# Second-half projection steps moved to PSUM banks 4 and 5, with the memory-norm transposes and the SSM-norm statistics rescheduled across the attention-output and SSM-output steps

A Trainium2 kernel in raw Bass, reviewed for correctness before it was run.

## The reference

~~~python
import jax, jax.numpy as jnp
from jax import lax
import numpy as np
D_MODEL = 1024
BATCH = 1
SEQ = 256
DEPTH = 1
SSM_EXPAND = 2
SSM_D_INNER = SSM_EXPAND * D_MODEL
SSM_HEAD_DIM = 64
SSM_HEADS = SSM_D_INNER // SSM_HEAD_DIM
SSM_GROUPS = 4
SSM_STATE = 128
SSM_CONV = 4
SSM_CHUNK = 128
SSM_CONV_DIM = SSM_D_INNER + 2 * SSM_GROUPS * SSM_STATE
ATT_HEADS = 16
ATT_HEAD_DIM = 64
ATT_WIDTH = ATT_HEADS * ATT_HEAD_DIM
IDX_HEADS = 8
IDX_HEAD_DIM = 64
TOPK_MAX = 256
Q_BLOCK = 128
NEG_INF = -1e30
MEM_LEN = 256
X_HEADS = 4
X_HEAD_DIM = D_MODEL // X_HEADS
MOE_GROUPS = 4
MOE_EXPERTS_PER_GROUP = 8
MOE_EXPERTS = MOE_GROUPS * MOE_EXPERTS_PER_GROUP
MOE_TOPK = 2
MOE_HIDDEN = 512
EPS = 1e-6
IN_SPLIT_SIZES = (SSM_D_INNER, SSM_CONV_DIM, SSM_HEADS,
                  ATT_WIDTH, ATT_HEAD_DIM, ATT_HEAD_DIM,
                  IDX_HEADS * IDX_HEAD_DIM, IDX_HEAD_DIM, IDX_HEADS,
                  D_MODEL, D_MODEL)
D_IN_PROJ = sum(IN_SPLIT_SIZES)
kernel_name = "hybrid_ssd_dsa_hmoe_block"
def _split_points():
    pts, acc = [], 0
    for s in IN_SPLIT_SIZES[:-1]:
        acc += s
        pts.append(acc)
    return pts
def rms_norm(x, g):
    xf = x.astype(jnp.float32)
    y = xf * lax.rsqrt(jnp.mean(xf * xf, axis=-1, keepdims=True) + EPS)
    return (y * g.astype(jnp.float32)).astype(x.dtype)
def causal_dwconv(x, w, bias):
    k = w.shape[1]
    xp = jnp.pad(x, ((0, 0), (k - 1, 0), (0, 0)))
    rhs = jnp.transpose(w)[:, None, :].astype(x.dtype)
    y = lax.conv_general_dilated(xp, rhs, window_strides=(1,), padding='VALID',
                                 dimension_numbers=('NWC', 'WIO', 'NWC'),
                                 feature_group_count=x.shape[-1])
    return y + bias.astype(x.dtype)
def ssd_chunked(xh, dt, a, bm, cm):
    b, l, h, p = xh.shape
    g, n = bm.shape[2], bm.shape[3]
    kh = h // g
    c = l // SSM_CHUNK
    q = SSM_CHUNK
    x = xh.reshape(b, c, q, g, kh, p)
    dt = dt.reshape(b, c, q, g, kh)
    bc = bm.reshape(b, c, q, g, n)
    cc = cm.reshape(b, c, q, g, n)
    a_cs = jnp.cumsum(dt * a.reshape(g, kh), axis=2)
    xdt = x * dt[..., None]
    seg = a_cs[:, :, :, None] - a_cs[:, :, None, :]
    causal = jnp.tril(jnp.ones((q, q), dtype=bool))[:, :, None, None]
    lmat = jnp.exp(jnp.where(causal, seg, -jnp.inf))
    cb = jnp.einsum('bctgn,bcsgn->bctsg', cc, bc)
    y_diag = jnp.einsum('bctsg,bctsgk,bcsgkp->bctgkp', cb, lmat, xdt)
    decay_states = jnp.exp(a_cs[:, :, -1:] - a_cs)
    states = jnp.einsum('bcsgn,bcsgk,bcsgkp->bcgkpn', bc, decay_states, xdt)
    chunk_decay = jnp.exp(a_cs[:, :, -1])
    def step(hprev, inp):
        st, dec = inp
        return hprev * dec[..., None, None] + st, hprev
    h0 = jnp.zeros((b, g, kh, p, n), jnp.float32)
    _, states_in = lax.scan(step, h0, (jnp.moveaxis(states, 1, 0), jnp.moveaxis(chunk_decay, 1, 0)))
    states_in = jnp.moveaxis(states_in, 0, 1)
    y_off = jnp.einsum('bctgn,bcgkpn,bctgk->bctgkp', cc, states_in, jnp.exp(a_cs))
    return (y_diag + y_off).reshape(b, l, h, p)
def ssm_branch(z, xbc, dt_raw, conv_w, conv_b, dt_bias, a_log, d_skip, ssm_norm):
    b, l, _ = z.shape
    xbc = jax.nn.silu(causal_dwconv(xbc, conv_w, conv_b))
    xs, bm, cm = jnp.split(xbc, [SSM_D_INNER, SSM_D_INNER + SSM_GROUPS * SSM_STATE], axis=-1)
    xh = xs.reshape(b, l, SSM_HEADS, SSM_HEAD_DIM).astype(jnp.float32)
    bm = bm.reshape(b, l, SSM_GROUPS, SSM_STATE).astype(jnp.float32)
    cm = cm.reshape(b, l, SSM_GROUPS, SSM_STATE).astype(jnp.float32)
    dt = jax.nn.softplus(dt_raw.astype(jnp.float32) + dt_bias.astype(jnp.float32))
    a = -jnp.exp(a_log.astype(jnp.float32))
    y = ssd_chunked(xh, dt, a, bm, cm) + d_skip.astype(jnp.float32)[:, None] * xh
    y = y.reshape(b, l, SSM_D_INNER).astype(z.dtype)
    return rms_norm(y * jax.nn.silu(z), ssm_norm)
def dsa_branch(q, k, v, qi, ki, wi):
    b, l, _ = q.shape
    topk = min(TOPK_MAX, l // 4)
    nb = l // Q_BLOCK
    q = q.reshape(b, nb, Q_BLOCK, ATT_HEADS, ATT_HEAD_DIM)
    qi = qi.reshape(b, nb, Q_BLOCK, IDX_HEADS, IDX_HEAD_DIM).astype(jnp.float32)
    wi = wi.reshape(b, nb, Q_BLOCK, IDX_HEADS).astype(jnp.float32) * (IDX_HEADS ** -0.5 * IDX_HEAD_DIM ** -0.5)
    kif = ki.astype(jnp.float32)
    slopes = jnp.exp2(-8.0 * jnp.arange(1, ATT_HEADS + 1, dtype=jnp.float32) / ATT_HEADS)
    spos = jnp.arange(l)
    gather = jax.vmap(lambda arr, ix: arr[ix])
    def block(args):
        blk, qb, qib, wib = args
        tpos = blk * Q_BLOCK + jnp.arange(Q_BLOCK)
        rel = jax.nn.relu(jnp.einsum('bthd,bsd->bths', qib, kif))
        iscore = jnp.einsum('bths,bth->bts', rel, wib)
        iscore = jnp.where(spos[None, None, :] <= tpos[None, :, None], iscore, NEG_INF)
        _, idx = lax.top_k(iscore, topk)
        ksel = gather(k, idx)
        vsel = gather(v, idx)
        s = jnp.einsum('bthd,btkd->bthk', qb, ksel).astype(jnp.float32) * (ATT_HEAD_DIM ** -0.5)
        dist = (tpos[None, :, None] - idx).astype(jnp.float32)
        s = s - slopes[:, None] * dist[:, :, None, :]
        valid = (idx <= tpos[None, :, None])[:, :, None, :]
        s = jnp.where(valid, s, -jnp.inf)
        p = jax.nn.softmax(s, axis=-1).astype(v.dtype)
        return jnp.einsum('bthk,btkd->bthd', p, vsel)
    xs = (jnp.arange(nb), jnp.moveaxis(q, 1, 0), jnp.moveaxis(qi, 1, 0), jnp.moveaxis(wi, 1, 0))
    o = lax.map(block, xs)
    return jnp.moveaxis(o, 0, 1).reshape(b, l, ATT_WIDTH)
def cross_attention(hn, mn, w_xq, w_xkv, w_xo):
    b, l, _ = hn.shape
    m = mn.shape[1]
    q = (hn @ w_xq).reshape(b, l, X_HEADS, X_HEAD_DIM)
    kv = (mn @ w_xkv).reshape(b, m, 2, X_HEADS, X_HEAD_DIM)
    k, v = kv[:, :, 0], kv[:, :, 1]
    s = jnp.einsum('blhd,bmhd->bhlm', q, k).astype(jnp.float32) * (X_HEAD_DIM ** -0.5)
    p = jax.nn.softmax(s, axis=-1).astype(v.dtype)
    o = jnp.einsum('bhlm,bmhd->blhd', p, v).reshape(b, l, D_MODEL)
    return o @ w_xo
def hierarchical_moe(hn, w_rg, b_rg, w_re, b_re, w_e_gate, w_e_up, w_e_down):
    b, l, d = hn.shape
    t = hn.reshape(b * l, d)
    glog = (t @ w_rg).astype(jnp.float32) + b_rg.astype(jnp.float32)
    gprob = jax.nn.softmax(glog, axis=-1)
    g_sel = jnp.argmax(gprob, axis=-1)
    pg = jnp.max(gprob, axis=-1)
    elog = ((t @ w_re).astype(jnp.float32) + b_re.astype(jnp.float32)).reshape(-1, MOE_GROUPS, MOE_EXPERTS_PER_GROUP)
    elog_g = jnp.take_along_axis(elog, g_sel[:, None, None], axis=1)[:, 0, :]
    eprob = jax.nn.softmax(elog_g, axis=-1)
    topv, topi = lax.top_k(eprob, MOE_TOPK)
    wts = pg[:, None] * topv / jnp.sum(topv, axis=-1, keepdims=True)
    gid = g_sel[:, None] * MOE_EXPERTS_PER_GROUP + topi
    comb = jnp.sum(jax.nn.one_hot(gid, MOE_EXPERTS, dtype=jnp.float32) * wts[..., None], axis=1).astype(t.dtype)
    out = jnp.zeros_like(t)
    for e in range(MOE_EXPERTS):
        hid = jax.nn.silu(t @ w_e_gate[e]) * (t @ w_e_up[e])
        out = out + comb[:, e:e + 1] * (hid @ w_e_down[e])
    return out.reshape(b, l, d)
def hybrid_layer(x, mem, norm_mix, w_in, conv_w, conv_b, dt_bias, a_log, d_skip, ssm_norm,
                 w_ssm_out, w_att_out, w_mix_out, norm_x, norm_mem, w_xq, w_xkv, w_xo,
                 norm_moe, w_rg, b_rg, w_re, b_re, w_e_gate, w_e_up, w_e_down):
    u = rms_norm(x, norm_mix)
    proj = u @ w_in
    z, xbc, dt_raw, q, k, v, qi, ki, wi, g_ssm, g_att = jnp.split(proj, _split_points(), axis=-1)
    y_ssm = ssm_branch(z, xbc, dt_raw, conv_w, conv_b, dt_bias, a_log, d_skip, ssm_norm) @ w_ssm_out
    y_att = dsa_branch(q, k, v, qi, ki, wi) @ w_att_out
    mix = jax.nn.sigmoid(g_ssm) * y_ssm + jax.nn.sigmoid(g_att) * y_att
    x = x + mix @ w_mix_out
    x = x + cross_attention(rms_norm(x, norm_x), rms_norm(mem, norm_mem), w_xq, w_xkv, w_xo)
    x = x + hierarchical_moe(rms_norm(x, norm_moe), w_rg, b_rg, w_re, b_re, w_e_gate, w_e_up, w_e_down)
    return x
def setup_inputs(seed: int = 0) -> dict:
    key = jax.random.key(seed)
    ks = jax.random.split(key, 32)
    f32 = jnp.float32
    L = DEPTH
    def w(k, shape, fan_in):
        return jax.random.normal(k, shape, f32) * (fan_in ** -0.5)
    def gain(k, shape):
        return 1.0 + 0.02 * jax.random.normal(k, shape, f32)
    def small(k, shape, s=0.01):
        return s * jax.random.normal(k, shape, f32)
    u = jax.random.uniform(ks[7], (L, SSM_HEADS), f32)
    dt0 = jnp.exp(u * (np.log(0.1) - np.log(0.001)) + np.log(0.001)).astype(f32)
    dt_bias = dt0 + jnp.log(-jnp.expm1(-dt0))
    return {
        "x": jax.random.normal(ks[0], (BATCH, SEQ, D_MODEL), f32),
        "mem": jax.random.normal(ks[1], (BATCH, MEM_LEN, D_MODEL), f32),
        "norm_mix": gain(ks[2], (L, D_MODEL)),
        "w_in": w(ks[3], (L, D_MODEL, D_IN_PROJ), D_MODEL),
        "conv_w": w(ks[4], (L, SSM_CONV_DIM, SSM_CONV), SSM_CONV),
        "conv_b": small(ks[5], (L, SSM_CONV_DIM), 0.02),
        "dt_bias": dt_bias,
        "a_log": jnp.log(jax.random.uniform(ks[8], (L, SSM_HEADS), f32, 1.0, 16.0)),
        "d_skip": gain(ks[9], (L, SSM_HEADS)),
        "ssm_norm": gain(ks[10], (L, SSM_D_INNER)),
        "w_ssm_out": w(ks[11], (L, SSM_D_INNER, D_MODEL), SSM_D_INNER),
        "w_att_out": w(ks[12], (L, ATT_WIDTH, D_MODEL), ATT_WIDTH),
        "w_mix_out": w(ks[13], (L, D_MODEL, D_MODEL), D_MODEL),
        "norm_x": gain(ks[14], (L, D_MODEL)),
        "norm_mem": gain(ks[15], (L, D_MODEL)),
        "w_xq": w(ks[16], (L, D_MODEL, D_MODEL), D_MODEL),
        "w_xkv": w(ks[17], (L, D_MODEL, 2 * D_MODEL), D_MODEL),
        "w_xo": w(ks[18], (L, D_MODEL, D_MODEL), D_MODEL),
        "norm_moe": gain(ks[19], (L, D_MODEL)),
        "w_rg": w(ks[20], (L, D_MODEL, MOE_GROUPS), D_MODEL),
        "b_rg": small(ks[21], (L, MOE_GROUPS)),
        "w_re": w(ks[22], (L, D_MODEL, MOE_EXPERTS), D_MODEL),
        "b_re": small(ks[23], (L, MOE_EXPERTS)),
        "w_e_gate": w(ks[24], (L, MOE_EXPERTS, D_MODEL, MOE_HIDDEN), D_MODEL),
        "w_e_up": w(ks[25], (L, MOE_EXPERTS, D_MODEL, MOE_HIDDEN), D_MODEL),
        "w_e_down": w(ks[26], (L, MOE_EXPERTS, MOE_HIDDEN, D_MODEL), MOE_HIDDEN),
        "norm_final": gain(ks[27], (D_MODEL,)),
    }
def reference(x, mem, norm_mix, w_in, conv_w, conv_b, dt_bias, a_log, d_skip, ssm_norm,
              w_ssm_out, w_att_out, w_mix_out, norm_x, norm_mem, w_xq, w_xkv, w_xo,
              norm_moe, w_rg, b_rg, w_re, b_re, w_e_gate, w_e_up, w_e_down, norm_final):
    h = x
    for i in range(DEPTH):
        h = hybrid_layer(h, mem, norm_mix[i], w_in[i], conv_w[i], conv_b[i], dt_bias[i], a_log[i],
                         d_skip[i], ssm_norm[i], w_ssm_out[i], w_att_out[i], w_mix_out[i],
                         norm_x[i], norm_mem[i], w_xq[i], w_xkv[i], w_xo[i], norm_moe[i],
                         w_rg[i], b_rg[i], w_re[i], b_re[i], w_e_gate[i], w_e_up[i], w_e_down[i])
    return rms_norm(h, norm_final)
_drawn_inputs = setup_inputs
def setup_inputs(seed=0):
    import zlib
    import numpy as np
    out = dict(_drawn_inputs(seed))
    spreads = {}
    factors = {'d_skip': 3.249,
     'ssm_norm': 2.702,
     'norm_x': 8.0,
     'norm_mem': 4.717,
     'b_rg': 54.096,
     'b_re': 29.76,
     'norm_final': 9.703,
     'norm_moe': 7.197}
    for name, (base, spread) in spreads.items():
        noise = np.random.default_rng([zlib.crc32(name.encode()), seed]).standard_normal(out[name].shape)
        drawn = base * np.exp(spread * noise) if base else spread * noise
        out[name] = __import__('jax').numpy.asarray(drawn.astype(out[name].dtype))
    for name, factor in factors.items():
        out[name] = (out[name] * factor).astype(out[name].dtype)
    return out
~~~

## The kernel before

This version passed the check below.

Parts that the change does not touch are left out, as marked.

~~~python
import concourse.bass as bass
from concourse import mybir
from contextlib import ExitStack
F32 = mybir.dt.float32
F32R = mybir.dt.float32r
I32 = mybir.dt.int32
ACT = mybir.ActivationFunctionType
ALU = mybir.AluOpType
AXX = mybir.AxisListType.X
P = 128
SEQ, D = 256, 1024
NT = SEQ // P
KT = D // P
EPS = 1e-6
D_INNER, N_STATE, N_GROUPS, SSM_HEADS, HEAD = 2048, 128, 4, 32, 64
CONV_K = 4
ATT_HEADS, IDX_HEADS, TOPK = 16, 8, 64
X_HEADS = 4
EXPERTS, GROUPS, PER_GROUP, HID = 32, 4, 8, 512
CAP = 64
PAIRS = EXPERTS // 2
MAX_PASSES = SEQ // CAP
NEG = -1e30
TAKEN = -3e38
UNIT = 2048
RING = 5
HI_RING = 3
N_PRM = 14
MOE_RING = 9
MOE_GROUPS = 6 * PAIRS
LOOPED = 12 * (PAIRS // 2 - 1)
C_Z, C_XS, C_B, C_C = 0, 2048, 4096, 4608
C_DT, C_Q, C_K, C_V, C_QI, C_KI, C_WI, C_GS, C_GA = 5120, 5152, 6176, 6240, 6304, 6816, 6880, 6888, 7912
SM_V, SM_WI, SM_DT, TM_W = 0, 64, 72, 128
def hybrid_block(nc, x, mem, norm_mix, w_in, conv_w, conv_b, dt_bias, a_log, d_skip, ssm_norm,
# ... lines 36 to 38 left out
    with ctx:
        def sb(name, shape, dt=F32):
            return ctx.enter_context(nc.sbuf_tensor(name, shape, dt))
        def sem(name):
            return ctx.enter_context(nc.semaphore(name))
        ctx.enter_context(nc.allow_non_contiguous_dma(reason="a few small parameter vectors"))
        KB = 1024
# ... lines 46 to 52 left out
        ctx.enter_context(nc.sbuf_tensor("arena", [P, (total + 64) // 4], F32))
# ... lines 54 to 151 left out
        S = place("S", [P, NT, 4, CAP], "work", F32R)
        ST = [place(f"ST{o}", [P, NT, P], "work", F32R, skip=(2 + o) * KB) for o in range(2)]
# ... lines 154 to 156 left out
        bank = [ctx.enter_context(nc.psum_tensor(f"bank{i}", [P, 512], F32)) for i in range(8)]
# ... lines 158 to 200 left out
        zsilu, gsig = sem("zsilu"), sem("gsig")
        r_ready, seg_ready, dec_ready, m_ready, y_ready, y_used = (
            sem(n) for n in ("r_ready", "seg_ready", "dec_ready", "m_ready", "y_ready", "y_used"))
        yg_ready, sq_ready, ssq_mm, ssq_rows = (sem(n) for n in ("yg_ready", "sq_ready", "ssq_mm", "ssq_rows"))
        y_hi_done, y_lo_done = sem("y_hi_done"), sem("y_lo_done")
        pv_lo, mix_ready, mix_hi, mix_lo, xo_lo = (
            sem(n) for n in ("pv_lo", "mix_ready", "mix_hi", "mix_lo", "xo_lo"))
        gn_ms, gn_rstd = sem("gn_ms"), sem("gn_rstd")
        xs_ready, xmx_ready, xexp_done, xpn_ready, xpt_ready, xpt_evac, xo_ready, xo_evac = (
            sem(n) for n in ("xs_ready", "xmx_ready", "xexp_done", "xpn_ready", "xpt_ready", "xpt_evac",
                             "xo_ready", "xo_evac"))
        rl_ready, rexp_in, rexp_done, rmask, rpos = (
# ... lines 213 to 223 left out
        GATE, UP, DOWN = 0, 2, 4
        FIRST_ROWS = (4, 2, 3, 5)
        FIRST_ORDER = (UP, UP + 1, GATE, GATE + 1, DOWN, DOWN + 1)
        TENTH = 3
# ... lines 228 to 238 left out
        def loop_place(j, o, off):
            g = turn_of(LOOPED) + 6 * o + off
            s = g % MOE_RING
            past = len(range(s, turn_of(LOOPED), MOE_RING))
            each = [m for m in range(12) if (turn_of(LOOPED) + m) % MOE_RING == s]
            return s, 16 * (past + each.index(6 * o + off) + 1) + 16 * len(each) * j
        convolved = [f"bc{b}" for b in range(8)] + [f"xs{b}" for b in range(16)]
        conv_and_q = [s for j in range(4) for s in convolved[6 * j:6 * j + 6] + [f"q{2 * j}", f"q{2 * j + 1}"]]
        steps = (["k", "tm"] + [f"qi{b}" for b in range(4)] + conv_and_q
                 + [f"z{b}" for b in range(16)]
                 + [f"g{b}" for b in range(16)] + [f"ao{b}" for b in range(8)] + [f"so{b}" for b in range(8)]
                 + [f"kx{b}" for b in range(8)] + [f"mo{c}{i}" for c in range(2) for i in range(NT)]
                 + [f"vx{c}{i}" for c in range(2) for i in range(NT)] + [f"qx{b}" for b in range(8)]
                 + [f"xo{c}{i}" for c in range(2) for i in range(NT)])
        STEP = {s: n for n, s in enumerate(steps)}
        by_dve = [s[:2] in ("ao", "so", "mo", "xo") for s in steps]
        by_conv = [s[:2] in ("bc", "xs") for s in steps]
        by_act = [not d and not c for d, c in zip(by_dve, by_conv)]
        CONV_0 = STEP["bc0"]
        conv_no = {s: n for n, s in enumerate(convolved)}
        bank_no = [(n - CONV_0) % 4 if CONV_0 <= n < STEP["z0"] else n % 2 for n in range(len(steps))]
        def score_bank(h, i):
            return bank[(4, 5, 0, 1)[2 * (h % 2) + i]]
        CB_AFTER = {"q3": (0, 1), "xs8": (2, 3)}
        XT_AFTER = {"xs5": [(0, 0)], "xs7": [(0, 1)], "xs9": [(1, 0)], "q5": [(1, 1)], "xs13": [(2, 0)], "xs15": [(2, 1)],
                    "q7": [(3, 0), (3, 1)]}
        def xt_bank(j, i):
            return bank[6 if (j, i) == (3, 1) else 7]
        def wait_evac(eng, name_or_n):
            n = STEP[name_or_n] if isinstance(name_or_n, str) else name_or_n
            if by_dve[n]:
                eng.wait_ge(evac_dve, sum(by_dve[:n + 1]))
            elif by_conv[n]:
                eng.wait_ge(conv_done, conv_no[steps[n]] + 1)
            else:
                eng.wait_ge(evac_act, sum(by_act[:n + 1]))
        def cols(w, c0, n):
            return w[0, :, c0:c0 + n].rearrange("(p t) n -> p t n", t=KT)
        def rows(w, half, c0):
# ... lines 278 to 281 left out
        for kind, w, c0, n in (("qi", w_in, C_QI, 2), *[(kind, w_in, c0, (j, j + 1)) for kind, c0, j in conv_and_q_units],
                               ("z", w_in, C_Z, 8), ("g", w_in, C_GS, 8), ("ao", w_att_out, 0, 4),
                               ("so", w_ssm_out, 0, 8), ("kx", w_xkv, 0, 4), ("mo", w_mix_out, 0, 2),
                               ("vx", w_xkv, D, 2), ("qx", w_xq, 0, 4), ("xo", w_xo, 0, 2)):
            for j in range(*n) if isinstance(n, tuple) else range(n):
                if kind == "ao":
                    units.append((f"ao{j}", w[0, :, 256 * j:256 * j + 256].rearrange("(t p) n -> p t n", p=P), 8))
                elif kind == "so":
                    units.append((f"so{j}", w[0, :, P * j:P * j + P].rearrange("(t p) n -> p t n", p=P), 16))
                elif kind in ("vx", "mo", "xo"):
                    for half in range(2):
                        src = cols(w, c0 + 512 * j, 512)[:, 4 * half:4 * half + 4, :] if kind == "vx" \
                            else rows(w, half, 512 * j)
                        units.append((f"{kind}{j}{half}", src, 4))
                        LAST_STEP[f"{kind}{j}{half}"] = f"{kind}{j}{half}"
                else:
                    units.append((f"{kind}{j}", cols(w, c0 + 256 * j, 256), KT))
                if kind == "so":
                    LAST_STEP[f"so{j}"] = f"so{j}"
                elif kind not in ("vx", "mo", "xo"):
                    LAST_STEP[f"{kind}{j}"] = f"{kind}{2 * j + 1}"
        UN = {u[0]: n for n, u in enumerate(units)}
        PIECES = [[(0, C_K, HEAD), (HEAD, C_KI, HEAD)],
# ... lines 305 to 311 left out
        FIRST_STEP = {f"{k}{2 * j}": f"{k}{j}" for k in ("qi", "bc", "xs", "q", "z", "g", "ao", "kx", "qx")
                      for j in range(8) if f"{k}{j}" in UN}
        FIRST_STEP.update({"k": "kk", "tm": "tm"})
        FIRST_STEP.update({f"so{j}": f"so{j}" for j in range(8)})
        FIRST_STEP.update({f"{k}{j}{h}": f"{k}{j}{h}" for k in ("vx", "mo", "xo") for j in range(2) for h in range(2)})
        def landed_value(n):
            return 16 * (n // RING + 1) + (16 * (len(PIECES[n % RING]) - 1) if n % RING < len(PIECES) else 0)
        def wait_low(eng, n):
            eng.wait_ge(lo_done, n + 1)
        def wait_used(eng, n):
            eng.wait_ge(proj_ready, STEP[LAST_STEP[units[n][0]]] + 1)
        block = ctx.enter_context(nc.Block())
        @block.sync
        def _(sp):
            def load_part(s, a, e, w, h):
                t = HID * D // P // w.shape[3]
                src = w[0:1, bass.ds(e, 1), :, :].rearrange("o e (p t) n -> p (o e t) n", p=P)
                src = src[:, t // 2 * h:t // 2 * h + t // 2, :]
                sp.dma_start(moe_slot[s][a][:, :].rearrange("p (t n) -> p t n", t=t // 2), src)\
                    .then_inc(moe_landed[s][a], 16)
            def first_load(g, a):
# ... lines 333 to 351 left out
            for n, (name, src, k) in enumerate(units):
# ... lines 353 to 359 left out
                if n < len(PIECES):
                    for d0, s0, w in PIECES[n]:
                        sp.dma_start(dst[:, :, d0:d0 + w], cols(w_in, s0, w)).then_inc(landed[n], 16)
                else:
                    sp.dma_start(dst, src).then_inc(landed[n % RING], 16)
                if n == 2:
                    for dst, src in small_dmas:
                        sp.dma_start(dst, src).then_inc(prm_in, 16)
                if name == "ao3":
                    sp.wait_ge(y_ready, 16)
                    for i in range(NT):
                        sp.dma_start(memx[:, i, :], mem[0, P * i:P * i + P, :]).then_inc(mem_in, 16)
                if name == "so4":
                    sp.wait_ge(proj_ready, STEP["g15"] + 1)
                    for i in range(NT):
                        sp.dma_start(xres[:, i, :], x[0, P * i:P * i + P, :]).then_inc(x_in, 16)
# ... lines 376 to 389 left out
            def over_ring(g, a, raw_slot=None, hi_slot=None):
                wait_used(sp, max(n for n in range(len(units)) if raw_slot == n % RING or hi_slot == n % HI_RING))
                first_load(g, a)
            over_ring(5, 1, raw_slot=3)
# ... lines 394 to 429 left out
        def _(pool):
# ... lines 431 to 467 left out
            def normalise(h):
                pool.wait_ge(rcp_ready, h // 2 + 1)
                pb = prob[:, 2 * (h // 2 % 2) + h % 2, :]
                for i, (a, b) in enumerate(((0, 128), (128, 384))):
                    k = 96 + 4 * (h // 2 % 2) + 2 * (h % 2) + i
                    last = nc.gpsimd.tensor_scalar(pb[:, a:b], pb[:, a:b], st[:, k:k + 1], None, ALU.mult)
# ... lines 474 to 524 left out
        def _(act):
            chain = [0]
            def link(ins):
                chain[0] += 1
                ins.then_inc(act_chain, 1)
                act.wait_ge(act_chain, chain[0])
            split = [0]
            def split_hi_through(n):
                while split[0] <= min(n, len(units) - 1):
                    m = split[0]
                    act.wait_ge(landed[m % RING], landed_value(m))
                    if m >= HI_RING:
                        wait_used(act, m - HI_RING)
                    w = unit_len(m)
                    nc.scalar.activation(hi_w[:, m % HI_RING, 0:w], raw_w[:, m % RING, 0:w], ACT.Copy)\
                        .then_inc(hi_done, 1)
                    split[0] += 1
            group = [0]
            def transposed_hi(dst, between=None):
                for i in range(NT):
                    for q in range(2):
                        g = group[0]
                        act.wait_ge(tr_gain, g + 1)
                        nc.scalar.activation(dst[:, 4 * q:4 * q + 4, P * i:P * i + P],
                                             tr_tmp[:, g % 2, :].rearrange("p (k t) -> p k t", k=4), ACT.Copy)\
                            .then_inc(tr_hi, 1)
                        group[0] += 1
                    if i == 0 and between is not None:
                        split_hi_through(between)
            def norm_stats(n, src, junk_to, between=None):
                for i in range(NT):
                    last = nc.scalar.activation(junk_to[:, i, :], src[:, i, :], ACT.Square,
                                                accum_out=st[:, 4 * n + i:4 * n + i + 1])
                last.then_inc(ssq_done, 1)
                if between is not None:
                    split_hi_through(between)
                act.wait_ge(ms_ready, n + 2)
                nc.scalar.activation(st[:, 4 * n + 2:4 * n + 4], st[:, 4 * n + 2:4 * n + 4], ACT.Sqrt)\
# ... lines 563 to 565 left out
            def norm_stats_by_tile(prefix, n, junk_to):
# ... lines 567 to 577 left out
                for i in range(NT):
                    act.wait_ge(ms_ready, 2 * n + i)
                    r = st[:, 4 * n + 2 + i:4 * n + 3 + i]
                    nc.scalar.activation(r, r, ACT.Sqrt).then_inc(rstd_done, 1)
            def evac(name, dst, scale=1.0, src=None):
                n = STEP[name]
                if name in FIRST_STEP:
                    split_hi_through(UN[FIRST_STEP[name]] + 2)
                act.wait_ge(proj_ready, n + 1)
                src = bank[bank_no[n]][:, 0:SEQ] if src is None else src
                nc.scalar.activation(dst, src, ACT.Copy, scale=scale).then_inc(evac_act, 1)
            act.wait_ge(ident_ready, 1)
            warm_sqrt()
# ... lines 591 to 593 left out
            for i in range(NT):
                act.wait_ge(ms_ready, i + 1)
                nc.scalar.activation(st[:, 2 + i:3 + i], st[:, 2 + i:3 + i], ACT.Sqrt).then_inc(rstd_done, 1)
            transposed_hi(u_hi, between=0)
            split_hi_through(2)
            act.wait_ge(consts, 1)
            act.wait_ge(proj_ready, STEP["k"] + 1)
            nc.scalar.activation(k2[0:HEAD, :], bank[0][0:HEAD, 0:SEQ], ACT.Copy)
            nc.scalar.activation(ki2[HEAD:P, :], bank[0][HEAD:P, 0:SEQ], ACT.Copy).then_inc(evac_act, 1)
            evac("tm", vwdT[:, :])
            act.wait_ge(prm_in, 16 * N_PRM)
            nc.scalar.activation(alog, alog, ACT.Exp)
# ... lines 606 to 613 left out
            for b in range(4):
                evac(f"qi{b}", qiT[:, b, :])
                if b >= 1:
                    relu(b - 1)
            relu(3)
            def conv_out(n):
                act.wait_ge(conv_done, n + 1)
                dst = bc[:, n, :] if n < 8 else ysT[:, n - 8, :]
                nc.scalar.activation(dst, cacc[:, n % 4, :], ACT.Silu).then_inc(conv_silu, 1)
            def conv_last_tap(n, name):
                if name in FIRST_STEP:
                    split_hi_through(UN[FIRST_STEP[name]] + 2)
                act.wait_ge(proj_ready, STEP[name] + 1)
                if n >= 4:
                    act.wait_ge(conv_silu, n - 3)
# ... lines 629 to 672 left out
            def normalise_odd(b):
                act.wait_ge(rcp_ready, b + 1)
                pb = prob[:, 2 * (b % 2) + 1, :]
                for i, (lo, hi) in enumerate(((0, 128), (128, 384))):
                    k = 98 + 4 * (b % 2) + i
                    last = nc.scalar.activation(pb[:, lo:hi], pb[:, lo:hi], ACT.Copy, scale=st[:, k:k + 1])
                last.then_inc(pn_odd, 1)
            for b in range(8):
                evac(f"z{2 * b}", zs[:, 2 * b, :])
                if b + 1 < 8:
                    exps(b + 1)
                if b >= 1:
                    values_hi(b - 1)
                normalise_odd(b)
                evac(f"z{2 * b + 1}", zs[:, 2 * b + 1, :])
            def square_y(b):
                act.wait_ge(yg_ready, b + 1)
# ... lines 690 to 696 left out
            def decays(b):
                for h in (2 * b, 2 * b + 1):
                    act.wait_ge(seg_ready, h + 1)
                    sg = seg[:, h % 4, :]
                    nc.scalar.activation(sg, sg, ACT.Exp).then_inc(dec_ready, 1)
# ... lines 702 to 704 left out
            decays(1)
            evac("g0", gates[:, 0, :])
            wait_evac(act, "z15")
            nc.scalar.activation(zs[:, :, :], zs[:, :, :], ACT.Silu).then_inc(zsilu, 1)
            evac("g1", gates[:, 1, :])
            decays(2)
            for b in range(2, 16):
                evac(f"g{b}", gates[:, b, :])
                if b + 1 < 16:
                    decays(b + 1)
                square_y(b - 2)
                if b >= 3:
                    gated_hi(b - 3)
            split_hi_through(UN["ao0"] + 2)
            square_y(14)
            gated_hi(13)
            square_y(15)
            wait_evac(act, "g15")
            nc.scalar.activation(gates[:, 8:16, :], gates[:, 8:16, :], ACT.Sigmoid).then_inc(gsig, 1)
            gated_hi(14)
            gated_hi(15)
            nc.scalar.activation(gates[:, 0:8, :], gates[:, 0:8, :], ACT.Sigmoid).then_inc(gsig, 1)
            split_hi_through(UN["ao1"] + 2)
            act.wait_ge(mem_in, 32)
            norm_stats(1, memx, memn, between=UN["ao2"] + 2)
            act.wait_ge(gn_ms, 1)
            nc.scalar.activation(rs_bc, rs_bc, ACT.Sqrt).then_inc(gn_rstd, 1)
            split_hi_through(UN["ao3"] + 2)
            transposed_hi(u_hi)
            for b in range(8):
                split_hi_through(UN[f"so{b}"] + 2)
                if b >= 1:
                    act.wait_ge(mix_ready, b)
                    nc.scalar.activation(a_hi[:, b - 1, :], mix_tmp[:, (b - 1) % 2, :], ACT.Copy).then_inc(mix_hi, 1)
            act.wait_ge(mix_ready, 8)
            nc.scalar.activation(a_hi[:, 7, :], mix_tmp[:, 1, :], ACT.Copy).then_inc(mix_hi, 1)
            for b in range(8):
                evac(f"kx{b}", kxT[:, b, :])
            split_hi_through(UN["mo00"] + 2)
            norm_stats_by_tile("mo", 2, xn1)
            def mem_values(c):
                for i in range(NT):
                    n = STEP[f"vx{c}{i}"]
                    evac(f"vx{c}{i}", vx[:, i, 512 * c:512 * c + 512], src=bank[n % 2][:, :])
            mem_values(0)
            transposed_hi(a_hi)
            mem_values(1)
            for b in range(8):
                evac(f"qx{b}", qxT[:, b, :], scale=(D // X_HEADS) ** -0.5)
            def cross_hi(h):
                act.wait_ge(xo_ready, h + 1)
                nc.scalar.activation(a_hi[:, 2 * h:2 * h + 2, :], bank[6 + h % 2][:, :].rearrange("p (c t) -> p c t", c=2),
                                     ACT.Copy).then_inc(xo_evac, 1)
            for h in range(X_HEADS):
                for i in range(NT):
                    n = NT * h + i
                    act.wait_ge(xmx_ready, n + 1)
                    if h >= 2:
                        act.wait_ge(xpt_ready, h - 1)
                    nc.scalar.activation(pX[:, 2 * (h % 2) + i, 0:256], score_bank(h, i)[:, 0:256], ACT.Exp,
                                         bias=st[:, 104 + n:105 + n],
                                         accum_out=st[:, 112 + n:113 + n]).then_inc(xexp_done, 1)
                if h >= 2:
                    cross_hi(h - 2)
# ... lines 769 to 815 left out
        def _(dve):
# ... lines 817 to 823 left out
            def split_lo_through(n):
                while split[0] <= min(n, len(units) - 1):
# ... lines 826 to 829 left out
                    tt(lo_w[:, m % RING, 0:w], raw_w[:, m % RING, 0:w], hi_w[:, m % HI_RING, 0:w].bitcast(F32),
                       ALU.subtract).then_inc(lo_done, 1)
            def inverse_mean(dst, half0, half1):
                link(ts_(dst, half0, half1, 1.0 / D, ALU.add, ALU.mult))
                link(ts_(dst, dst, EPS, None, ALU.add))
                return nc.vector.reciprocal(dst, dst)
            def norm_rows(n, src, dst):
                dve.wait_ge(ssq_done, n + 2)
                c = 4 * n
# ... lines 839 to 841 left out
                for i in range(NT):
                    ts_(dst[:, i, :], src[:, i, :], st[:, c + 2 + i:c + 3 + i], None, ALU.mult).then_inc(xn_ready, 1)
            def columns_of(i, gain, hiT, loT, tiles=1):
                def low(i, q, g):
                    dve.wait_ge(tr_hi, g + 1)
# ... lines 847 to 1024 left out
            def exponents(b):
# ... lines 1026 to 1030 left out
                for a in range(2):
# ... lines 1032 to 1036 left out
                    ts_(sg[:, 256:384], rr[:, 128:256], bias3[:, 2, h:h + 1], 0.0, ALU.add, ALU.min)\
                        .then_inc(seg_ready, 1)
            exponents(0)
            for b in range(16):
                if b + 1 < 16:
                    exponents(b + 1)
                if b == 0:
                    values_lo(7)
                if b >= 1:
                    y_out(b - 1)
                if b % 2 == 0:
                    split_lo_through(UN[f"g{b // 2}"] + 2)
                if b >= 4:
                    gated_lo(b - 4)
            y_out(15)
            split_lo_through(UN["ao0"] + 2)
            for b in range(12, 16):
                gated_lo(b)
            dve.wait_ge(gsig, 1)
            def att_gate(b):
                n = STEP[f"ao{b}"]
                if b % 2 == 0:
                    split_lo_through(UN[f"ao{b // 2}"] + 2)
                dve.wait_ge(proj_ready, n + 1)
                tt(gates[:, 8 + b, :], bank[n % 2][:, 0:SEQ], gates[:, 8 + b, :], ALU.mult).then_inc(evac_dve, 1)
            for b in range(8):
                att_gate(b)
                if b == 1:
                    dve.wait_ge(ssq_mm, 4)
                    nc.vector.tensor_copy(rs_bc, bank[2][:, 0:SEQ]).then_inc(ssq_rows, 1)
                if b == 2:
                    dve.wait_ge(ssq_mm, 5)
                    link(ts_(rs_bc, bank[2][:, SEQ:2 * SEQ], 1.0 / (32 * D_INNER), EPS, ALU.mult, ALU.add))
                    nc.vector.reciprocal(rs_bc, rs_bc).then_inc(gn_ms, 1)
                if b == 3:
                    norm_rows(1, memx, memn)
                if b == 5:
                    columns_of(0, g_mem, u_hi, m_lo)
                if b == 7:
                    columns_of(1, g_mem, u_hi, m_lo)
            dve.wait_ge(gn_rstd, 1)
            dve.wait_ge(gsig, 2)
            for b in range(8):
                n = STEP[f"so{b}"]
                split_lo_through(UN[f"so{b}"] + 2)
                link(tt(gates[:, b, :], gates[:, b, :], rs_bc, ALU.mult))
                dve.wait_ge(proj_ready, n + 1)
                if b == 0:
                    dve.wait_ge(pv_lo, 8)
                m = mix_tmp[:, b % 2, :]
                if b >= 2:
                    dve.wait_ge(mix_hi, b - 1)
                tt(m, bank[n % 2][:, 0:SEQ], gates[:, b, :], ALU.mult).then_inc(evac_dve, 1)
                wait_evac(dve, n)
                tt(m, m, gates[:, 8 + b, :], ALU.add).then_inc(mix_ready, 1)
                dve.wait_ge(mix_hi, b + 1)
                tt(a_lo[:, b, :], m, a_hi[:, b, :].bitcast(F32), ALU.subtract).then_inc(mix_lo, 1)
            def residual_add(prefix, c, i):
                n = STEP[f"{prefix}{c}{i}"]
                dve.wait_ge(proj_ready, n + 1)
                d = xres[:, i, 512 * c:512 * c + 512]
                tt(d, bank[n % 2][:, :], d, ALU.add).then_inc(evac_dve, 1)
                split_lo_through(UN[f"{prefix}00"] + 3 + 2 * c + i)
            def inverse_mean_of_rows(nn, i):
                dve.wait_ge(ssq_done, 2 * nn + i)
                r, k = st[:, 4 * nn + 2 + i:4 * nn + 3 + i], 140 + 4 * (nn - 2) + 2 * i
                inverse_mean(r, st[:, k:k + 1], st[:, k + 1:k + 2]).then_inc(ms_ready, 1)
                return r
            def residual_and_norm(prefix, nn, dst):
                split_lo_through(UN[f"{prefix}00"] + 2)
                for c in range(2):
                    for i in range(NT):
                        residual_add(prefix, c, i)
                for i in range(NT):
                    wait_evac(dve, f"{prefix}1{i}")
                    r = inverse_mean_of_rows(nn, i)
                    dve.wait_ge(rstd_done, 2 * nn + i)
                    ts_(dst[:, i, :], xres[:, i, :], r, None, ALU.mult).then_inc(xn_ready, 1)
            for j in range(4):
                split_lo_through(UN[f"kx{j}"] + 2)
            dve.wait_ge(x_in, 32)
            residual_and_norm("mo", 2, xn1)
            split_lo_through(UN["vx10"])
            columns_of(0, g_x, a_hi, a_lo, NT)
            split_lo_through(UN["qx0"])
            for j in range(4):
# ... lines 1123 to 1133 left out
            def cross_probs(h):
                for i in range(NT):
                    n = NT * h + i
                    dve.wait_ge(xexp_done, n + 1)
                    link(nc.vector.reciprocal(st[:, 120 + n:121 + n], st[:, 112 + n:113 + n]))
                    pb = pX[:, 2 * (h % 2) + i, 0:256]
# ... lines 1140 to 1304 left out
        def _(pe):
            mm, tp = nc.tensor.matmul, nc.tensor.transpose
            group = [0]
            def use_unit(name):
                wait_low(pe, UN[name])
                return parts(name)
            def product(dst, left, right, first, last):
                mm(dst, left[0], right[0], start=first, stop=False)
                mm(dst, left[0], right[1], start=False, stop=False)
# ... lines 1314 to 1334 left out
            def fm_step(name, w, c0, act_parts, nk=KT):
# ... lines 1336 to 1339 left out
                last.then_inc(proj_ready, 1)
            def tm_steps(prefix, c, act_parts, sem=None, halves=None, between=None):
                banks = {}
                for half in range(2):
# ... lines 1344 to 1454 left out
            def prob_transposes(b):
                for a in range(2):
                    pe.wait_ge((pn_ready, pn_odd)[a], b + 1)
                    if b == 0:
                        pe.wait_ge(conv_done, len(conv_no))
                    else:
                        pe.wait_ge(pt_evac, 2 * (b - 1) + a + 1)
# ... lines 1462 to 1464 left out
                    last.then_inc(pt_ready, 1)
            def weighted_sum(dst, left0, left1, right):
                mm(dst[:, 0:256], left0, right[:, 0:256], start=True, stop=False, skip_group_check=True)
                return mm(dst[:, 128:256], left1, right[:, 256:384], start=False, stop=True, skip_group_check=True)
            def values(b):
                pe.wait_ge(pt_evac, 2 * b + 2)
# ... lines 1471 to 1490 left out
            def cumsum_rows(b):
                if b < 2:
                    pe.wait_ge(sc_used, 16)
                else:
                    pe.wait_ge(seg_ready, 2 * (b - 1))
                for a in range(2):
                    left = head_sel[:, 2 * b + a:2 * b + a + 1].to_broadcast([P, P])
# ... lines 1498 to 1513 left out
                if b == 0:
                    values(7)
                pe.wait_ge(m_ready, 2 * b + 2)
                if b >= 2:
                    pe.wait_ge(y_used, b - 1)
                else:
                    pe.wait_ge(pv_lo, 7 + b)
                for a in range(2):
                    h = 2 * b + a
                    last = weighted_sum(bank[6 + b % 2][64 * a:64 * a + 64, :], xdt[:, 0, HEAD * h:HEAD * h + HEAD],
                                        xdt[:, 1, HEAD * h:HEAD * h + HEAD], mdec[:, 2 * ((b + 1) % 2) + a, :])
                last.then_inc(y_ready, 1)
                if b in (6, 10, 14):
                    sum_squares((b - 6) // 4)
            for b in range(8):
                if b % 2 == 0:
                    w = use_unit(f"ao{b // 2}")
                fm_step(f"ao{b}", w, P * (b % 2), a_parts)
                if b == 1:
                    sum_squares(3)
                if b == 2:
                    pe.wait_ge(ssq_rows, 1)
                    mm(bank[2][:, SEQ:2 * SEQ], ones[:, :], rs_bc, start=True, stop=True).then_inc(ssq_mm, 1)
                if b == 4:
                    pe.wait_ge(gn_ms, 1)
                    transposes_of(memn, 0)
                if b == 6:
                    transposes_of(memn, 1)
            pe.wait_ge(y_lo_done, 16)
            for b in range(8):
                w = use_unit(f"so{b}")
                fm_step(f"so{b}", w, 0, y_parts, 16)
            pe.wait_ge(tr_evac, 8)
            for b in range(8):
                if b % 2 == 0:
                    w = use_unit(f"kx{b // 2}")
                fm_step(f"kx{b}", w, P * (b % 2), m_parts)
            for c in range(2):
                tm_steps("mo", c, a_parts, mix_lo, (4, 8))
            tm_steps("vx", 0, m_parts)
            transposes(xn1)
            tm_steps("vx", 1, m_parts)
            pe.wait_ge(tr_evac, 12)
            for b in range(8):
                if b % 2 == 0:
                    w = use_unit(f"qx{b // 2}")
                fm_step(f"qx{b}", w, P * (b % 2), a_parts)
            wait_evac(pe, "qx7")
            def x_scores(h):
                for i in range(NT):
                    if h < 2:
                        pe.wait_ge(seg_ready, 32)
                    else:
                        pe.wait_ge(xexp_done, NT * (h - 2) + i + 1)
                    for c in range(2):
                        last = mm(score_bank(h, i)[:, 0:256], qxT[:, 2 * h + c, P * i:P * i + P], kxT[:, 2 * h + c, :],
                                  start=(c == 0), stop=(c == 1))
                    last.then_inc(xs_ready, 1)
            def x_turned(h):
                pe.wait_ge(xpn_ready, NT * (h + 1))
                if h >= 2:
                    pe.wait_ge(xpt_evac, h - 1)
                for m in range(2):
                    for i in range(NT):
                        last = tp(bank[2 + h % 2][:, 256 * m + P * i:256 * m + P * i + P],
                                  pX[:, 2 * (h % 2) + i, P * m:P * m + P], ident[:, :])
                last.then_inc(xpt_ready, 1)
            def x_values(h):
# ... lines 1582 to 1586 left out
                for c in range(2):
                    f0 = 256 * h + P * c
                    for m in range(2):
                        last = mm(bank[6 + h % 2][:, 256 * c:256 * c + 256], vx[:, m, f0:f0 + P],
                                  pXT[:, m, 256 * (h % 2):256 * (h % 2) + 256], start=(m == 0), stop=(m == 1))
                last.then_inc(xo_ready, 1)
# ... lines 1593 to 1598 left out
                if h >= 1:
                    x_values(h - 1)
            x_values(X_HEADS - 1)
            def rows_turned(c, i):
                g = group[0]
                wait_evac(pe, f"xo{c}{i}")
                pe.wait_ge(tr_evac, g - 1)
                for k in range(4):
                    last = tp(bank[2 + g % 2][:, P * k:P * k + P], xres[:, i, 512 * c + P * k:512 * c + P * k + P], ident[:, :])
                last.then_inc(tr_ready, 1)
                group[0] += 1
            def router_logits(c, i):
                pe.wait_ge(tr_evac, 13 + 2 * c + i)
                for k in range(4 * c, 4 * c + 4):
                    last = mm(bank[4 + i][:, 0:36], tT[:, k, P * i:P * i + P], wr[:, k, :], start=(k == 0), stop=(k == KT - 1))
                if c == 1:
                    last.then_inc(rl_ready, 1)
            tm_steps("xo", 0, a_parts, xo_lo, (2, 4))
            tm_steps("xo", 1, a_parts, xo_lo, (2, 4), between=lambda: [rows_turned(0, i) for i in range(NT)])
            pe.wait_ge(xexp_done, 8)
            for i in range(NT):
                rows_turned(1, i)
            for c in range(2):
                for i in range(NT):
                    router_logits(c, i)
            def residual_sum(i, c):
                return mm(acc_bank[i][c][:, :], ident[:, :], xres[:, i, 512 * c:512 * c + 512], start=True,
                          stop=False, skip_group_check=True)
            for i, c in ((0, 0), (0, 1), (1, 0)):
                residual_sum(i, c)
            pe.wait_ge(rmask, 1)
            m_t = rt[:, 320:384].rearrange("p (i n) -> p i n", i=NT)
            mm(bank[5][:, 0:32], tri[:, :], m_t[:, 0, :], start=True, stop=True)
            mm(bank[5][:, 32:64], ones[:, :], m_t[:, 0, :], start=True, stop=False)
            mm(bank[5][:, 32:64], tri[:, :], m_t[:, 1, :], start=False, stop=True)
            mm(bank[5][:, 64:96], ones[:, :], m_t[:, 0, :], start=True, stop=False)
            mm(bank[5][:, 64:96], ones[:, :], m_t[:, 1, :], start=False, stop=True).then_inc(rpos, 1)
# ... lines 1636 to 1747 left out
_INS = ["x", "mem", "norm_mix", "w_in", "conv_w", "conv_b", "dt_bias", "a_log", "d_skip", "ssm_norm",
        "w_ssm_out", "w_att_out", "w_mix_out", "norm_x", "norm_mem", "w_xq", "w_xkv", "w_xo", "norm_moe",
        "w_rg", "b_rg", "w_re", "b_re", "w_e_gate", "w_e_up", "w_e_down", "norm_final"]
_OUTS = [((1, 256, 1024), "float32")]
def kernel(**inputs):
# ... lines 1753 to 1758 left out
    for name in _INS:
        a = _np.ascontiguousarray(inputs[name])
        arrays[f"in_{name}_dram"] = a
        args.append(nc.dram_tensor(f"in_{name}_dram", a.shape, _mybir.dt.from_np(a.dtype), kind="ExternalInput").ap())
    for i, (shape, dtype) in enumerate(_OUTS):
        dt = _mybir.dt.from_np(_np.dtype(dtype))
        args.append(nc.dram_tensor(f"out_{i}_dram", shape, dt, kind="ExternalOutput").ap())
# ... lines 1766 to 1769 left out
~~~

## The change

The change aims to remove stalls on the tensor engine around the output projections. The second column halves of `mo`, `vx` and `xo` go to banks 4 and 5 through `bank_no`, so they need not wait for the first halves to leave banks 0 and 1. The sum-of-squares reduction and the memory-norm transposes are issued later, behind more matmul work. The second memory tile is transposed after `so0`, and its hi/lo split is done inside the `so` loop on the scalar and vector engines.

~~~diff
--- before.py
+++ after.py
@@ -255,9 +255,10 @@
         by_conv = [s[:2] in ("bc", "xs") for s in steps]
         by_act = [not d and not c for d, c in zip(by_dve, by_conv)]
         CONV_0 = STEP["bc0"]
         conv_no = {s: n for n, s in enumerate(convolved)}
-        bank_no = [(n - CONV_0) % 4 if CONV_0 <= n < STEP["z0"] else n % 2 for n in range(len(steps))]
+        bank_no = [(n - CONV_0) % 4 if CONV_0 <= n < STEP["z0"] else 4 + n % 2 if s[:3] in ("mo1", "vx1", "xo1") else n % 2
+                   for n, s in enumerate(steps)]
         def score_bank(h, i):
             return bank[(4, 5, 0, 1)[2 * (h % 2) + i]]
         CB_AFTER = {"q3": (0, 1), "xs8": (2, 3)}
         XT_AFTER = {"xs5": [(0, 0)], "xs7": [(0, 1)], "xs9": [(1, 0)], "q5": [(1, 1)], "xs13": [(2, 0)], "xs15": [(2, 1)],
@@ -539,10 +540,10 @@
                     nc.scalar.activation(hi_w[:, m % HI_RING, 0:w], raw_w[:, m % RING, 0:w], ACT.Copy)\
                         .then_inc(hi_done, 1)
                     split[0] += 1
             group = [0]
-            def transposed_hi(dst, between=None):
-                for i in range(NT):
+            def transposed_hi(dst, between=None, tiles=range(NT)):
+                for i in tiles:
                     for q in range(2):
                         g = group[0]
                         act.wait_ge(tr_gain, g + 1)
                         nc.scalar.activation(dst[:, 4 * q:4 * q + 4, P * i:P * i + P],
@@ -729,11 +730,13 @@
             norm_stats(1, memx, memn, between=UN["ao2"] + 2)
             act.wait_ge(gn_ms, 1)
             nc.scalar.activation(rs_bc, rs_bc, ACT.Sqrt).then_inc(gn_rstd, 1)
             split_hi_through(UN["ao3"] + 2)
-            transposed_hi(u_hi)
+            transposed_hi(u_hi, tiles=(0,))
             for b in range(8):
                 split_hi_through(UN[f"so{b}"] + 2)
+                if b == 1:
+                    transposed_hi(u_hi, tiles=(1,))
                 if b >= 1:
                     act.wait_ge(mix_ready, b)
                     nc.scalar.activation(a_hi[:, b - 1, :], mix_tmp[:, (b - 1) % 2, :], ACT.Copy).then_inc(mix_hi, 1)
             act.wait_ge(mix_ready, 8)
@@ -744,9 +747,9 @@
             norm_stats_by_tile("mo", 2, xn1)
             def mem_values(c):
                 for i in range(NT):
                     n = STEP[f"vx{c}{i}"]
-                    evac(f"vx{c}{i}", vx[:, i, 512 * c:512 * c + 512], src=bank[n % 2][:, :])
+                    evac(f"vx{c}{i}", vx[:, i, 512 * c:512 * c + 512], src=bank[bank_no[n]][:, :])
             mem_values(0)
             transposed_hi(a_hi)
             mem_values(1)
             for b in range(8):
@@ -1057,24 +1060,21 @@
                 n = STEP[f"ao{b}"]
                 if b % 2 == 0:
                     split_lo_through(UN[f"ao{b // 2}"] + 2)
                 dve.wait_ge(proj_ready, n + 1)
-                tt(gates[:, 8 + b, :], bank[n % 2][:, 0:SEQ], gates[:, 8 + b, :], ALU.mult).then_inc(evac_dve, 1)
+                tt(gates[:, 8 + b, :], bank[bank_no[n]][:, 0:SEQ], gates[:, 8 + b, :], ALU.mult).then_inc(evac_dve, 1)
             for b in range(8):
                 att_gate(b)
-                if b == 1:
+                if b == 2:
+                    norm_rows(1, memx, memn)
+                if b == 3:
                     dve.wait_ge(ssq_mm, 4)
                     nc.vector.tensor_copy(rs_bc, bank[2][:, 0:SEQ]).then_inc(ssq_rows, 1)
-                if b == 2:
+                if b == 5:
                     dve.wait_ge(ssq_mm, 5)
                     link(ts_(rs_bc, bank[2][:, SEQ:2 * SEQ], 1.0 / (32 * D_INNER), EPS, ALU.mult, ALU.add))
                     nc.vector.reciprocal(rs_bc, rs_bc).then_inc(gn_ms, 1)
-                if b == 3:
-                    norm_rows(1, memx, memn)
-                if b == 5:
-                    columns_of(0, g_mem, u_hi, m_lo)
-                if b == 7:
-                    columns_of(1, g_mem, u_hi, m_lo)
+            columns_of(0, g_mem, u_hi, m_lo)
             dve.wait_ge(gn_rstd, 1)
             dve.wait_ge(gsig, 2)
             for b in range(8):
                 n = STEP[f"so{b}"]
@@ -1085,18 +1085,20 @@
                     dve.wait_ge(pv_lo, 8)
                 m = mix_tmp[:, b % 2, :]
                 if b >= 2:
                     dve.wait_ge(mix_hi, b - 1)
-                tt(m, bank[n % 2][:, 0:SEQ], gates[:, b, :], ALU.mult).then_inc(evac_dve, 1)
+                tt(m, bank[bank_no[n]][:, 0:SEQ], gates[:, b, :], ALU.mult).then_inc(evac_dve, 1)
                 wait_evac(dve, n)
                 tt(m, m, gates[:, 8 + b, :], ALU.add).then_inc(mix_ready, 1)
                 dve.wait_ge(mix_hi, b + 1)
                 tt(a_lo[:, b, :], m, a_hi[:, b, :].bitcast(F32), ALU.subtract).then_inc(mix_lo, 1)
+                if b == 0:
+                    columns_of(1, g_mem, u_hi, m_lo)
             def residual_add(prefix, c, i):
                 n = STEP[f"{prefix}{c}{i}"]
                 dve.wait_ge(proj_ready, n + 1)
                 d = xres[:, i, 512 * c:512 * c + 512]
-                tt(d, bank[n % 2][:, :], d, ALU.add).then_inc(evac_dve, 1)
+                tt(d, bank[bank_no[n]][:, :], d, ALU.add).then_inc(evac_dve, 1)
                 split_lo_through(UN[f"{prefix}00"] + 3 + 2 * c + i)
             def inverse_mean_of_rows(nn, i):
                 dve.wait_ge(ssq_done, 2 * nn + i)
                 r, k = st[:, 4 * nn + 2 + i:4 * nn + 3 + i], 140 + 4 * (nn - 2) + 2 * i
@@ -1528,37 +1530,39 @@
             for b in range(8):
                 if b % 2 == 0:
                     w = use_unit(f"ao{b // 2}")
                 fm_step(f"ao{b}", w, P * (b % 2), a_parts)
-                if b == 1:
+                if b == 3:
                     sum_squares(3)
-                if b == 2:
+                if b == 5:
                     pe.wait_ge(ssq_rows, 1)
                     mm(bank[2][:, SEQ:2 * SEQ], ones[:, :], rs_bc, start=True, stop=True).then_inc(ssq_mm, 1)
-                if b == 4:
+                if b == 7:
                     pe.wait_ge(gn_ms, 1)
                     transposes_of(memn, 0)
-                if b == 6:
-                    transposes_of(memn, 1)
             pe.wait_ge(y_lo_done, 16)
             for b in range(8):
                 w = use_unit(f"so{b}")
                 fm_step(f"so{b}", w, 0, y_parts, 16)
+                if b == 0:
+                    transposes_of(memn, 1)
             pe.wait_ge(tr_evac, 8)
             for b in range(8):
                 if b % 2 == 0:
                     w = use_unit(f"kx{b // 2}")
                 fm_step(f"kx{b}", w, P * (b % 2), m_parts)
-            for c in range(2):
-                tm_steps("mo", c, a_parts, mix_lo, (4, 8))
+            tm_steps("mo", 0, a_parts, mix_lo, (4, 8))
+            pe.wait_ge(seg_ready, 32)
+            tm_steps("mo", 1, a_parts, mix_lo, (4, 8))
             tm_steps("vx", 0, m_parts)
             transposes(xn1)
             tm_steps("vx", 1, m_parts)
             pe.wait_ge(tr_evac, 12)
             for b in range(8):
                 if b % 2 == 0:
                     w = use_unit(f"qx{b // 2}")
                 fm_step(f"qx{b}", w, P * (b % 2), a_parts)
+            wait_evac(pe, "vx11")
             wait_evac(pe, "qx7")
             def x_scores(h):
                 for i in range(NT):
                     if h < 2:
@@ -1613,8 +1617,9 @@
                     last = mm(bank[4 + i][:, 0:36], tT[:, k, P * i:P * i + P], wr[:, k, :], start=(k == 0), stop=(k == KT - 1))
                 if c == 1:
                     last.then_inc(rl_ready, 1)
             tm_steps("xo", 0, a_parts, xo_lo, (2, 4))
+            pe.wait_ge(xexp_done, 8)
             tm_steps("xo", 1, a_parts, xo_lo, (2, 4), between=lambda: [rows_turned(0, i) for i in range(NT)])
             pe.wait_ge(xexp_done, 8)
             for i in range(NT):
                 rows_turned(1, i)
~~~

## The check

The check is the build for the chip, then a run in the instruction-level simulator with its race detector on. The run must end, and the outputs must be finite and agree with the reference within bounds. The ways it can end:

A. it passes
B. a data race: two accesses to the same memory (SBUF, PSUM or DRAM) that nothing orders, a PSUM bank conflict among them
C. a semaphore race: a wait that different increments can meet, or an increment or clear that is not ordered with a wait and can change what the wait sees
D. deadlock or hang: instructions wait on each other for ever, whether the build finds the cycle, the simulator stops, or the run times out
E. NaN or inf turns up in an output or on the way
F. wrong values: finite, but they differ from the reference by more than the check allows
G. a read of memory that was never written or still holds another tile's data, or an access out of bounds
H. the build refuses the kernel: no space, an operand or instruction that the hardware rules do not allow, or a check of the builder such as low-precision accumulation
I. the chip stops the program with an error

## The review, before the run

**ACT against DVE in the `so` loop (least trusted).** Two handshakes now interleave between these engines: `mix_ready`/`mix_hi`, and `tr_gain`/`tr_hi` for the second memory tile.

DVE, trip b=0:
- It writes `mix_tmp[:, 0, :]` and raises `mix_ready` to 1.
- It executes `dve.wait_ge(mix_hi, b + 1)`, that is `mix_hi >= 1`.
- It writes `a_lo[:, 0, :]`.
- Only then does the new `if b == 0: columns_of(1, g_mem, u_hi, m_lo)` run.

ACT:
- Trip b=0 only calls `split_hi_through(UN["so0"] + 2)`, because the mix copy is under `if b >= 1`.
- Trip b=1 calls `split_hi_through(UN["so1"] + 2)`, then the new `transposed_hi(u_hi, tiles=(1,))`.
- After that it waits `mix_ready >= 1` and issues the copy that carries the first `.then_inc(mix_hi, 1)`.

`transposed_hi` starts each group with `act.wait_ge(tr_gain, g + 1)`. The input norm used groups 0 to 3 and memory tile 0 used groups 4 and 5, so memory tile 1 starts at g=6 and waits for `tr_gain >= 7`. The producer is the gain step that fills `tr_tmp` from the PSUM transposes. That step belongs to `columns_of` on DVE; its body is not shown, but it takes `gain` and its `low` waits on `tr_hi`.

By that point DVE has run `columns_of` only for groups 0 to 5, so `tr_gain` is 6. The seventh increment needs `columns_of(1, ...)`, which sits behind `mix_hi >= 1`. The first `mix_hi` increment sits behind `tr_gain >= 7`. Each engine runs in order, so neither moves.

No visible code outside ACT increments `mix_hi`. PE cannot break the cycle: it finishes `so0`, transposes memory tile 1, and later stops for the evacuation of `so1`. Before the change, both `columns_of` calls and all of `transposed_hi(u_hi)` preceded the `so` loop, so the cycle did not exist.

**Does something fail earlier?**
- `norm_rows(1, ...)` at b=2: DVE waits for ACT's Sqrt, which is behind `between=UN["ao2"] + 2`. That splits `so0` and waits for the last use of `ao1`, the step `ao3`. PE can reach `ao3`: its low part was split before the `ao` loop and bank 1 was freed by `att_gate(1)`. Safe.
- Bank 2: `sum_squares(3)` follows `ao3`, and DVE copies after `ssq_mm >= 4`. PE waits `ssq_rows >= 1` after `ao5`. DVE raises `gn_ms` after reading the second half, and PE waits on it before `transposes_of(memn, 0)`. Safe, and no cycle.
- Order of statistics: ACT does `norm_stats(1, ...)` before `act.wait_ge(gn_ms, 1)`, and DVE now produces them in the same order. Safe.
- Tile 0: PE transposes after `ao7`, DVE runs `columns_of(0, ...)` after the `ao` loop, and ACT answers before its `so` loop. Its prior splits wait only on `ao5`. Safe.
- `memn` and `memx`: ACT's Square already wrote `memn` at this place, and `ssq_done` still orders DVE's overwrite. Safe.

**Banks 4 and 5 (after the stall).**
- `mo10`, `mo11` are steps 96 and 97; `vx10`, `vx11` are 100 and 101; `xo10`, `xo11` are 112 and 113. All map to banks 4 and 5.
- `pe.wait_ge(seg_ready, 32)` covers the decay rows before `mo1`.
- `wait_evac(pe, "vx11")` covers the scores.
- `pe.wait_ge(xexp_done, 8)` covers `xo1`.
- The visible evacuations use `bank[bank_no[n]]`. The bank choice in `tm_steps` is not shown and could still be `n % 2`; a mismatch there would matter only if the run got that far.

**Shapes and numerics.** No operand shape, dtype or arithmetic changes.

Chances: A 3%, B 3%, C 1%, D 90%, E 0.5%, F 1%, G 1%, H 0.3%, I 0.2%.

Forecast: D.

## The result

The version deadlocked.

~~~text
DeadlockException: Deadlock detected!
simulate(): machine quiescent with 9 timeline(s) still parked — deadlock:
  core 0 I-1625: parked on SemWait { wait: SyncWait { sync_type: semaphore, id: 132, ant_name: Some("tr_gain"), wait_mode: sem_ge_imm, wait_value: Some(7), wait_reg: None }, receive_overhead_ns: 8 }
  core 0 I-1627: parked on DeviceAcquire { device: Engine { engine: Activation, component: WAIT_STAGE }, role: OTHER, parts: DeviceParts { mask: 65535, mode: 0 } }
  core 0 I-1629: parked on DeviceAcquire { device: Engine { engine: Activation, component: WAIT_STAGE }, role: OTHER, parts: DeviceParts { mask: 65535, mode: 0 } }
  core 0 I-1631: parked on DeviceAcquire { device: Engine { engine: Activation, component: WAIT_STAGE }, role: OTHER, parts: DeviceParts { mask: 65535, mode: 0 } }
  core 0 I-227: parked on SemWait { wait: SyncWait { sync_type: semaphore, id: 149, ant_name: Some("proj_ready"), wait_mode: sem_ge_imm, wait_value: Some(82), wait_reg: None }, receive_overhead_ns: 0 }
  core 0 I-2840: parked on SemWait { wait: SyncWait { sync_type: semaphore, id: 201, ant_name: Some("mix_hi"), wait_mode: sem_ge_imm, wait_value: Some(1), wait_reg: None }, receive_overhead_ns: 7 }
  core 0 I-2842: parked on DeviceAcquire { device: Engine { engine: DVE, component: WAIT_STAGE }, role: OTHER, parts: DeviceParts { mask: 65535, mode: 0 } }
  core 0 I-6251: parked on SemWait { wait: SyncWait { sync_type: semaphore, id: 126, ant_name: Some("lo_done"), wait_mode: sem_ge_imm, wait_value: Some(44), wait_reg: None }, receive_overhead_ns: 12 }
  core 0 I-9083: parked on SemWait { wait: SyncWait { sync_type: semaphore, id: 96, ant_name: Some("barrier_Pool_Activation_PE_DVE_SP_gather"), wait_mode: sem_ge_imm, wait_value: Some(4), wait_reg: None }, receive_overhead_ns: 8 }
  Core 0: DVE waits for ACT, ACT waits for DVE.
  The program has branches, so an instruction said to be still to come may never run.
  Core 0: DVE is stuck at I-2840 (TensorTensor, kernel.py:1093): mix_hi (Sem201) is 0 and must be >= 1. ACT I-1629 (Activation, kernel.py:741) would add 1, but comes 2 instructions after I-1625, where ACT is stuck; 7 more instructions would add to it.
  Core 0: ACT is stuck at I-1625 (Activation, kernel.py:549): tr_gain (Sem132) is 6 and must be >= 7. DVE I-2843 (TensorTensor, kernel.py:862) would add 1, but comes 2 instructions after I-2840, where DVE is stuck; 5 more instructions would add to it.
[cut]
~~~

## The repair

A later version passed the same check. Against the failing version:

~~~diff
--- before.py
+++ after.py
@@ -728,23 +728,23 @@
             split_hi_through(UN["ao1"] + 2)
             act.wait_ge(mem_in, 32)
             norm_stats(1, memx, memn, between=UN["ao2"] + 2)
             act.wait_ge(gn_ms, 1)
             nc.scalar.activation(rs_bc, rs_bc, ACT.Sqrt).then_inc(gn_rstd, 1)
             split_hi_through(UN["ao3"] + 2)
             transposed_hi(u_hi, tiles=(0,))
             for b in range(8):
                 split_hi_through(UN[f"so{b}"] + 2)
-                if b == 1:
-                    transposed_hi(u_hi, tiles=(1,))
                 if b >= 1:
                     act.wait_ge(mix_ready, b)
                     nc.scalar.activation(a_hi[:, b - 1, :], mix_tmp[:, (b - 1) % 2, :], ACT.Copy).then_inc(mix_hi, 1)
+                if b == 1:
+                    transposed_hi(u_hi, tiles=(1,))
             act.wait_ge(mix_ready, 8)
             nc.scalar.activation(a_hi[:, 7, :], mix_tmp[:, 1, :], ACT.Copy).then_inc(mix_hi, 1)
             for b in range(8):
                 evac(f"kx{b}", kxT[:, b, :])
             split_hi_through(UN["mo00"] + 2)
             norm_stats_by_tile("mo", 2, xn1)
             def mem_values(c):
                 for i in range(NT):
                     n = STEP[f"vx{c}{i}"]
~~~

## Which parts matter

Each of these was run through the same check:

- only the part of the repair at lines 737 to 738 (from `if b == 1:`) of the failing version: deadlocked, as before
- only the part of the repair at lines 742 to 742 (from `act.wait_ge(mix_ready, 8)`) of the failing version: deadlocked, as before

## Why

**The lines at fault.** Two placements made by the change form a cycle between the scalar engine (ACT) and the vector engine (DVE).

DVE, code order in trip b=0 of the `so` loop:
- The add into `m` carries `.then_inc(mix_ready, 1)`.
- `dve.wait_ge(mix_hi, b + 1)` asks for `mix_hi >= 1`, and `tt(a_lo[:, b, :], ...)` follows it.
- Only then comes the new `columns_of(1, g_mem, u_hi, m_lo)`.

ACT, code order in its own `so` loop:
- Trip 0 only splits weights, because the copy stands under `if b >= 1`.
- Trip 1 splits weights, then runs the new `transposed_hi(u_hi, tiles=(1,))`.
- Only then comes the copy that makes the first `.then_inc(mix_hi, 1)`.

**The arithmetic.** `transposed_hi` waits `tr_gain >= g + 1`. Its first call, on the input norm, used four groups (0 to 3), and memory tile 0 used two (4 and 5). The next call therefore starts at g=6 and asks for 7. The tool reports `tr_gain` at 6 with 7 needed, at I-1625.

The seventh increment is DVE's I-2843, which comes after I-2840, the `a_lo` subtraction, where DVE is parked. I-2840 needs `mix_hi >= 1`, and `mix_hi` is 0. The first increment is ACT's I-1629, which comes after I-1625.

The remaining counts agree. After the first increment, seven more copies raise `mix_hi`, eight in all. Five more gains raise `tr_gain`: the other group of memory tile 1 and four for `g_x`.

**The other parked entries.** In `steps`, `so0` is step 78, so `proj_ready >= 82` stands for the end of `so3`. If the units begin with `kk` and `tm`, `so3` is unit 43 and `lo_done >= 44` is its low part. DVE had split only through `so2` at b=0. Both waits fit work that stopped because DVE stopped. The engines of I-227 and I-6251 are not named in the message, and part of the unit list is left out.

**The repair.** It moves `transposed_hi(u_hi, tiles=(1,))` below the `mix_hi` copy in ACT's trip 1. ACT then waits for `mix_ready >= 1`, which DVE raises before its own `mix_hi` wait, and sets `mix_hi` to 1. DVE passes to `columns_of(1, ...)` and raises `tr_gain`, and ACT's later wait is met. No wait or increment is changed or dropped, so this is a cure and does not merely silence the check.

**The part runs.** The two hunks are one move, and neither works alone.
- Adding only the later call leaves the early one in front of the copy, so the same cycle stands.
- Deleting only the early call leaves nobody to split memory tile 1 at this place. By the code, DVE's `low` inside `columns_of` would wait for `tr_hi`, while ACT at b=2 waits for `mix_ready >= 2`. That run is shown as deadlocked without its message, so this path is an inference.

**What has no part in it.** Banks 4 and 5 for `mo1`, `vx1` and `xo1`, their new waits, the moved statistics and the PE-side `transposes_of` calls all remain in the version that passed.

**Not settled.** Most of the body of `columns_of` is left out. That its gain step raises `tr_gain` rests on the tool's line for I-2843.

## On a chip

It would hang on a chip too. The Trainium skill, "TensorE: Matmul & The Clock Gate", says the ScalarE and VectorE queues are strictly first-in, first-out, so neither increment could overtake the wait in front of it, and "Debugging Trainium Hangs" lists unsatisfiable semaphore waits among the causes of a kernel hang. No chip run is shown.

## The review in hindsight

The review was right in cause and letter. The deciding step was to write out both engines' code order around the two handshakes and then count groups: "memory tile 1 starts at g=6 and waits for `tr_gain >= 7`", against six increments already made. The tool printed the same two semaphores with the same values. Noticing that ACT's trip 0 issues no `mix_hi` copy was what showed that the first increment lay behind the new call.

One side remark was off. The review said PE "later stops for the evacuation of `so1`". The visible code has `use_unit(f"so{b}")` before each `fm_step`, and DVE's trip 0 splits low parts only through `so2`. PE would therefore meet the wait for the low part of `so3` before any wait inside that step. The parked `lo_done >= 44` fits this if the unit list begins with `kk` and `tm`. PE cannot break the cycle in either case, so the forecast did not depend on it.

## What to carry to other kernels

When a handshake is moved into a loop where the same two engines already exchange another one, write down each engine's order of waits and increments for the first trips. If one in-order engine has A's wait before the increment that B's wait needs, the other has B's wait before the increment that A's wait needs, and nothing else can meet either wait, they stop for ever. Watch for loops that lag by a trip: here ACT's copy for trip 0 is issued in trip 1, so a call placed at the top of trip 1 still stands before the first increment. A move within an in-order queue has to be checked as a whole, since removing the early call alone or adding the late one alone still deadlocked.
